# A change to a kernel

A Trainium2 kernel in raw Bass. Each change is traced through the code before it is run; then its result is given, and at the end why.

## The inputs

From the reference program:

~~~python
D_MODEL = 1024
BATCH = 1
SEQ = 256
DEPTH = 2
HEAD_DIM = 64
ROPE_THETA = 10000.0
A_HEADS = 8
A_CONFIGS = ((128, 1), (512, 4), (2048, 16))
B_HEADS = 8
B_KV_HEADS = 2
B_WINDOW = 128
C_HEADS = 8
IDX_HEADS = 8
IDX_DIM = 64
TOPK_MAX = 256
QUERY_BLOCK = 128
BAND_BLOCK = 128
D_FF = 2816
LN_EPS = 1e-5
DN_ALPHA = (2 * DEPTH) ** 0.25
DN_BETA = (8 * DEPTH) ** -0.25
A_W = A_HEADS * HEAD_DIM
B_QW = B_HEADS * HEAD_DIM
B_KW = B_KV_HEADS * HEAD_DIM
C_W = C_HEADS * HEAD_DIM
IN_SIZES = (A_W, A_W, A_W,
            B_QW, B_KW, B_KW,
            C_W, HEAD_DIM, HEAD_DIM,
            IDX_HEADS * IDX_DIM, IDX_DIM, IDX_HEADS,
            D_MODEL, D_MODEL, D_MODEL)
D_IN = sum(IN_SIZES)
D_ATTN = D_MODEL // 2
ATTN_HEADS = D_ATTN // HEAD_DIM
Q_BLOCK = 128
D_CONV = D_MODEL // 4
CONV_K = 3
D_POOL = D_MODEL // 4
POOL_WINDOWS = (2, 4, 8, 16)
POOL_GROUPS = len(POOL_WINDOWS)
POOL_GROUP_DIM = D_POOL // POOL_GROUPS
POOL_OUT_DIM = D_MODEL // POOL_GROUPS
def setup_inputs(seed=0):
    out = dict(first_inputs(seed))
    for name, value in second_inputs(seed + 1).items():
        if name != "x":
            out[name + "_2"] = value
    return out
def setup_inputs(seed=0):
    import zlib
    import numpy as np
    out = dict(_drawn_inputs(seed))
    spreads = {}
    factors = {'sink_b': 8.0, 'q_norm_g_2': 8.0, 'k_norm_g_2': 8.0, 'norm_ffn_g_2': 2.988}
    for name, (base, spread) in spreads.items():
        noise = np.random.default_rng([zlib.crc32(name.encode()), seed]).standard_normal(out[name].shape)
        drawn = base * np.exp(spread * noise) if base else spread * noise
        out[name] = __import__('jax').numpy.asarray(drawn.astype(out[name].dtype))
    for name, factor in factors.items():
        out[name] = (out[name] * factor).astype(out[name].dtype)
    return out
~~~

## The kernel

This version passes the check below. Parts that the changes do not touch are left out, as marked.

~~~python
from contextlib import ExitStack
import numpy as np
import concourse.bass as bass
from concourse import mybir
F32 = mybir.dt.float32
F32R = mybir.dt.float32r
I32 = mybir.dt.int32
ALU = mybir.AluOpType
ACT = mybir.ActivationFunctionType
AX = mybir.AxisListType.X
P = 128
SEQ, DM, LAYERS = 256, 1024, 2
TT = SEQ // P
KT = DM // P
HD = 64
HEADS = 8
DFF = 2816
PANEL = 512
FJ = DFF // 256
RING = 3
CH = 2048
# ... lines 22 to 30 left out
PHASES = ["ffn", "mix1", "ffn"] * LAYERS + ["mix2", "ffn"] * LAYERS
PH2 = 3 * LAYERS
CHUNKS = {"ffn": 3 * FJ, "mix1": 36, "mix2": 30}
BASE = [sum(CHUNKS[kind] for kind in PHASES[:ph]) for ph in range(len(PHASES) + 1)]
G = [base // RING for base in BASE]
# ... lines 36 to 42 left out
def two_pi_parts():
    rest, parts = 2 * np.pi, []
    for _ in range(4):
        step = 2.0 ** (np.floor(np.log2(rest)) - 7)
# ... lines 47 to 73 left out
def build_program(nc, d, out):
    with ExitStack() as ctx:
        def sem(name):
            return ctx.enter_context(nc.semaphore(name))
        def sb(name, shape, dt=F32, scope=ctx):
            return scope.enter_context(nc.sbuf_tensor(name, shape, dt))
        def bank(name):
            return ctx.enter_context(nc.psum_tensor(name, [P, PANEL], F32))
        A = [bank("bankA0"), bank("bankA1")]
        O = [bank(f"bankO{i}") for i in range(4)]
# ... lines 84 to 86 left out
        xT_hi = sb("xT_hi", [P, KT, SEQ], F32R)
        xT_lo = sb("xT_lo", [P, KT, SEQ], F32R)
        with ExitStack() as down:
            hT_hi = sb("hT_hi", [P, 2, SEQ], F32R, scope=down)
            hT_lo = sb("hT_lo", [P, 2, SEQ], F32R, scope=down)
            last_hi = sb("last_hi", [P, 2, SEQ], F32R, scope=down)
            last_lo = sb("last_lo", [P, 2, SEQ], F32R, scope=down)
            mid_hi = sb("mid_hi", [P, 2, SEQ], F32R, scope=down)
            mid_lo = sb("mid_lo", [P, 2, SEQ], F32R, scope=down)
# ... lines 96 to 117 left out
        oT_hi["A"] = sb("oT_hiA", [P, 4, SEQ], F32R)
        oT_lo["A"] = sb("oT_loA", [P, 4, SEQ], F32R)
# ... lines 120 to 201 left out
        lo_done = sem("lo_done")
        chunk_used = sem("chunk_used")
        x_ready = sem("x_ready")
        xT_psum = sem("xT_psum")
        xT_hi_done = sem("xT_hi_done")
        xT_lo_done = sem("xT_lo_done")
        gu_ready = sem("gu_ready")
# ... lines 209 to 214 left out
        acc_ready = sem("acc_ready")
# ... lines 216 to 218 left out
        gb_loaded = sem("gb_loaded")
# ... lines 220 to 277 left out
        def chunk_no(g, i):
            return g * RING + (i + 1)
# ... lines 280 to 288 left out
        for ph, kind in enumerate(PHASES):
            for i in range(CHUNKS[kind]):
                if i in OWN_SLOT[kind]:
# ... lines 292 to 294 left out
                    elif kind != "ffn" and i > 1:
# ... lines 296 to 301 left out
        def slot(ph, i):
            return slots[ph, i]
        def wait_slot(act, ph, i, used):
            if used is not None:
                act.wait_ge(chunk_used, used)
            elif (ph, i) in freed_by:
                act.wait_ge(chunk_used, freed_by[ph, i])
        def sp_chunk(sp, g, i, pieces):
            sp.wait_ge(lo_done, chunk_no(g, i))
# ... lines 311 to 316 left out
        def act_split(act, ph, g, i, n=CH, used=None):
            act.wait_ge(raw_loaded[i % RING], loaded(g, i))
            wait_slot(act, ph, i, used)
            act.activation(cut(W_HI[slot(ph, i)], n), cut(w_raw[:, i % RING, :], n), ACT.Copy).then_inc(hi_done, 1)
# ... lines 321 to 326 left out
        def act_part(act, i):
# ... lines 328 to 332 left out
            act.activation(W_HI[slot(0, h)][:, lo:hi], w_raw[:, h, lo:hi], ACT.Copy).then_inc(part_hi if i in EARLY_PARTS else hi_done, 1)
        def dve_part(dve, i):
# ... lines 335 to 339 left out
            dve.tensor_tensor(W_LO[slot(0, h)][:, lo:hi], w_raw[:, h, lo:hi], W_HI[slot(0, h)][:, lo:hi].bitcast(F32),
                              ALU.subtract).then_inc(part_lo if i in EARLY_PARTS else lo_done, 1)
        def dve_split(dve, ph, g, i, n=CH):
            dve.wait_ge(hi_done, chunk_no(g, i))
            dve.tensor_tensor(cut(W_LO[slot(ph, i)], n), cut(w_raw[:, i % RING, :], n), cut(W_HI[slot(ph, i)], n).bitcast(F32),
                              ALU.subtract).then_inc(lo_done, 1)
# ... lines 346 to 349 left out
        def pe_part(pe, at, dst, tok, k0, nk, first, last, hiT, loT, n=PANEL, col=0, pitch=PANEL):
            for t in range(nk):
                c = t * pitch + col
                mm = three(pe, dst[:, 0:n], hiT[:, k0 + t, tok * P:(tok + 1) * P],
                           loT[:, k0 + t, tok * P:(tok + 1) * P],
                           W_HI[at][:, c:c + n], W_LO[at][:, c:c + n],
                           first and t == 0, last and t == nk - 1)
            return mm
        def x_source(ph):
            return (hn, hn_ready, (ph - PH2) * 4) if ph >= PH2 and PHASES[ph] in ("mix2", "ffn") else (x, x_ready, ph * 4)
        def pe_transposes(pe, ph, tok, half):
            buf, ready, base = x_source(ph)
            pe.wait_ge(ready, base + 2 * tok + half + 1)
            if tok == 1:
                pe.wait_ge(xT_lo_done, ph * 4 + (half + 1))
            for q in range(4):
                kt = 4 * half + q
                mm = pe.transpose(T[half][:, q * P:(q + 1) * P], buf[:, tok, kt * P:(kt + 1) * P], ident)
# ... lines 368 to 374 stand in the diff
                pe_transposes(pe, ph + 1, 0, half)
        def idle_products(pe, count):
            for i in range(count):
                pe.matmul(A[1][:, :], hT_hi[:, 0, 0:P], hT_hi.rearrange("p k c -> p (k c)"), start=True, stop=True,
                          skip_group_check=True)
        def pe_start_panel(pe, g, banks, ready):
            for kt in range(KT):
# ... lines 382 to 386 left out
                elif t == 2:
                    pe.wait_ge(lo_done, chunk_no(g, h) + RING)
                for tok in range(TT):
                    mm = pe_part(pe, slot(0, h), banks[tok], tok, kt, 1, kt == 0, kt == KT - 1, xT_hi, xT_lo, col=t * PANEL)
                    if tok == 0 and kt == KT - 1:
                        mm.then_inc(ready, 1)
                if t == 3:
                    mm.then_inc(chunk_used, 1)
        def pe_first_panel(pe, ph, g, banks, ready, n=PANEL):
            for tok in range(TT):
                for h in range(2):
                    pe.wait_ge(xT_lo_done, ph * 4 + (2 * tok + h + 1))
                    pe.wait_ge(lo_done, chunk_no(g, h) + RING)
# ... lines 400 to 406 stand in the diff
                        mm.then_inc(chunk_used, 1)
                    elif h == 1:
                        mm.then_inc(ready, 1)
                if tok == 0:
                    pe_transposes(pe, ph, 1, 1)
        def act_xT(act, ph, tok, halves=(0, 1)):
            for half in halves:
                act.wait_ge(xT_psum, ph * 4 + (2 * tok + half + 1))
                act.activation(xT_hi[:, 4 * half:4 * half + 4, tok * P:(tok + 1) * P],
                               T[half].rearrange("p (k c) -> p k c", k=4), ACT.Copy).then_inc(xT_hi_done, 1)
        def act_start(act, part):
            act.wait_ge(xT_loaded[part], 16)
            o = (slice(None), slice(2 * part, 2 * part + 2), slice(None))
            act.activation(xT_hi[o], xT_raw[o], ACT.Copy).then_inc(xT_hi_done, 1)
        def dve_start(dve, part):
            dve.wait_ge(xT_hi_done, part + 1)
            o = (slice(None), slice(2 * part, 2 * part + 2), slice(None))
            dve.tensor_tensor(xT_lo[o], xT_raw[o], xT_hi[o].bitcast(F32), ALU.subtract).then_inc(xT_lo_done, 1)
        def dve_xT(dve, ph, tok, halves=(0, 1)):
            for half in halves:
                dve.wait_ge(xT_hi_done, ph * 4 + (2 * tok + half + 1))
                o = (slice(None), slice(4 * half, 4 * half + 4), slice(tok * P, (tok + 1) * P))
                dve.tensor_tensor(xT_lo[o], T[half].rearrange("p (k c) -> p k c", k=4),
                                  xT_hi[o].bitcast(F32), ALU.subtract).then_inc(xT_lo_done, 1)
        def sp_ffn(sp, ph, w_in, w_out, after_first=None):
            g = G[ph]
            def load_in(gg, i, k, h):
                v = w_raw[:, i % RING, :].rearrange("p (t s c) -> p t s c", t=4, s=2)
                sp_chunk(sp, gg, i, [(v[:, :, s, :], w_in[h, :, :, s, bass.ds(k * 256, 256)]) for s in range(2)])
            def load_out(gg, i, k):
                v = w_raw[:, i % RING, :].rearrange("p (t c) -> p t c", t=2)
                sp_chunk(sp, gg, i, [(v[:, t, :], w_out[bass.ds(k * 256 + t * P, P), :]) for t in range(2)])
# ... lines 439 to 450 left out
            if 0 < ph < PH2:
                sp_gain_bias(sp, ph, d["ln_g"][ph // 3, ph % 3, :], d["ln_b"][ph // 3, ph % 3, :])
            if ph < LAST and PHASES[ph + 1] == "mix2":
                sp.wait_ge(x_ready, ph * 4 + 4)
                sp.dma_start(mix_gain[:], d["norm_mix_g_2"][(ph + 1 - PH2) // 2].partition_broadcast(P)).then_inc(gain_loaded, 16)
            if ph == 0:
                for j in range(1, FJ - 1):
# ... lines 458 to 463 left out
                    elif j == 4:
                        sp.dma_start(wide[:, P + HD:], d["c_wide"][:, P + HD:]).then_inc(masks_loaded, 16)
                    elif j == 5:
                        sp.dma_start(gb[:, 0, :], d["ln_g"][0, 0, :].partition_broadcast(P)).then_inc(gb_loaded, 16)
                    elif j == 6:
                        sp.dma_start(gb[:, 1, :], d["ln_b"][0, 0, :].partition_broadcast(P)).then_inc(gb_loaded, 16)
            else:
                with sp.Fori(1, FJ - 1) as j:
# ... lines 472 to 474 left out
            load_out(g, 32, FJ - 1)
        H_STEPS = 2 * FJ
        HT_STEPS = FJ + 1
        def pe_ffn(pe, ph):
            g, f = G[ph], FFNS.index(ph)
            def down_half(i, tok, n, first, last, hi, lo):
                return pe_part(pe, slot(ph, i), O[2 * tok + n], tok, 0, 2, first, last, hi, lo, col=n * PANEL, pitch=DM)
            def down(i, tok, first, last, hi, lo):
                for n in range(2):
                    mm = down_half(i, tok, n, first, last, hi, lo)
                return mm
            def gate_up_half(gg, i, h):
                pe.wait_ge(lo_done, chunk_no(gg, i + h) + RING)
                for tok in range(TT):
                    mm = pe_part(pe, slot(ph, i + h), A[tok], tok, 4 * h, 4, h == 0, h == 1, xT_hi, xT_lo)
                    if h == 1 and tok == 0:
                        mm.then_inc(gu_ready, 1)
                mm.then_inc(chunk_used, 2 if i + h == 29 else 1)
            def gate_up(gg, i):
                for h in range(2):
                    gate_up_half(gg, i, h)
            def h_transposes(k, toks=range(TT), to=0):
                for tok in toks:
                    pe.wait_ge(h_ready, f * H_STEPS + (2 * k + tok + 1))
                    for t in range(2):
                        mm = pe.transpose(T[to][:, (2 * t + tok) * P:(2 * t + tok + 1) * P],
                                          h_sb[:, tok * 256 + t * P:tok * 256 + (t + 1) * P], ident)
# ... lines 502 to 507 stand in the diff
                pe_first_panel(pe, ph, g, O[0:2], gu_ready)
            gate_up_half(g, 2, 0)
            if ph == 0:
                pe.wait_ge(consts_loaded, 16)
            h_transposes(0)
            gate_up_half(g, 2, 1)
            hT_made(1)
            pe.wait_ge(lo_done, chunk_no(g, 4) + RING)
            for tok in range(TT):
                mm = down(4, tok, True, False, hT_hi, hT_lo)
            mm.then_inc(chunk_used, 1)
            with pe.Fori(1, FJ - 4) as j:
                h_transposes(j)
                gate_up(g + j, 2)
                hT_made(j + 1)
                pe.wait_ge(lo_done, chunk_no(g + j, 4) + RING)
                for tok in range(TT):
                    mm = down(4, tok, False, False, hT_hi, hT_lo)
                mm.then_inc(chunk_used, 1)
            h_transposes(FJ - 4)
            gate_up(g, 23)
            hT_made(FJ - 3)
            pe.wait_ge(lo_done, chunk_no(g, 25) + RING)
            for tok in range(TT):
                mm = down(25, tok, False, False, hT_hi, hT_lo)
            mm.then_inc(chunk_used, 1)
            h_transposes(FJ - 3)
            gate_up(g, 26)
            hT_made(FJ - 2)
# ... lines 537 to 542 stand in the diff
            pe.wait_ge(lo_done, chunk_no(g, 31) + RING)
            down(31, 0, False, False, mid_hi, mid_lo)
            h_transposes(FJ - 1, (1,), 1)
            hT_made(FJ)
            pe.wait_ge(lo_done, chunk_no(g, 32) + RING)
            for n in range(2):
                down_half(32, 0, n, False, True, last_hi, last_lo).then_inc(acc_ready, 1)
            down(28, 1, False, False, hT_hi, hT_lo)
# ... lines 551 to 568 stand in the diff
                        act.wait_ge(chunk_used, chunk_no(gg, i) + RING)
                    if banks is A:
                        act.wait_ge(h_ready, f * H_STEPS + (2 * k + tok - 1))
                    act.activation(th_sb[:, tok * 256:(tok + 1) * 256], banks[tok][:, 0:256], ACT.Tanh,
                                   scale=0.5).then_inc(th_ready, 1)
            def hT(k, dst):
                act.wait_ge(hT_psum, f * HT_STEPS + (k + 1))
                act.activation(dst[:], T[0].rearrange("p (k c) -> p k c", k=2), ACT.Copy).then_inc(hT_hi_done, 1)
            def last_hT(tok):
                act.wait_ge(hT_psum, f * HT_STEPS + (FJ + tok))
                act.activation(last_hi[:, :, tok * P:(tok + 1) * P], hT_cols(T[tok], tok), ACT.Copy).then_inc(hT_hi_done, 1)
            tanh(0, O, g, 1)
            act_split(act, ph, g, 4)
            hT(0, hT_hi)
            act_split(act, ph, g, 5)
            tanh(1, A, g, 3)
            act_split(act, ph, g, 6)
            hT(1, hT_hi)
            with act.Fori(1, FJ - 4) as j:
                act_split(act, ph, g + j, 4, used=chunk_no(g + j, 4))
                act_split(act, ph, g + j, 5, used=chunk_no(g + j, 5))
                tanh(j + 1, A, g + j, 3)
                act_split(act, ph, g + j, 6, used=chunk_no(g + j, 6))
                hT(j + 1, hT_hi)
            act_split(act, ph, g, 25)
            act_split(act, ph, g, 26)
            tanh(FJ - 3, A, g, 24)
            act_split(act, ph, g, 27)
            hT(FJ - 3, hT_hi)
            if before_last is not None:
                before_last()
            for i in range(28, 31):
                act_split(act, ph, g, i)
            tanh(FJ - 2, A, g, 27)
            act_split(act, ph, g, 31)
# ... lines 604 to 617 stand in the diff
                    dve.scalar_tensor_tensor(th_sb[:, c], th_sb[:, c], 1.0, banks[tok][:, 0:256], ALU.add,
                                             ALU.mult).then_inc(t1_done, 1)
                    dve.wait_ge(t1_done, n)
                    dve.scalar_tensor_tensor(h_sb[:, c], th_sb[:, c], h_scale, banks[tok][:, 256:512], ALU.mult,
                                             ALU.mult).then_inc(h_ready, 1)
            def hT(k, hi, lo):
# ... lines 624 to 626 left out
            def last_hT(tok):
                dve.wait_ge(hT_hi_done, f * HT_STEPS + (FJ + tok))
                c = slice(tok * P, (tok + 1) * P)
                dve.tensor_tensor(last_lo[:, :, c], hT_cols(T[tok], tok), last_hi[:, :, c].bitcast(F32),
                                  ALU.subtract).then_inc(hT_lo_done, 1)
            dve_split(dve, ph, g, 2)
            dve_split(dve, ph, g, 3)
            step(0, O)
            dve_split(dve, ph, g, 4)
            hT(0, hT_hi, hT_lo)
            dve_split(dve, ph, g, 5)
            step(1, A)
            dve_split(dve, ph, g, 6)
            hT(1, hT_hi, hT_lo)
            if angles is not None:
                angles[0](dve)
            with dve.Fori(1, FJ - 4) as j:
                dve_split(dve, ph, g + j, 4)
                dve_split(dve, ph, g + j, 5)
                step(j + 1, A)
                dve_split(dve, ph, g + j, 6)
                hT(j + 1, hT_hi, hT_lo)
            dve_split(dve, ph, g, 25)
            dve_split(dve, ph, g, 26)
            step(FJ - 3, A)
            if angles is not None:
                angles[1](dve)
            dve_split(dve, ph, g, 27)
            hT(FJ - 3, hT_hi, hT_lo)
            for i in range(28, 31):
                dve_split(dve, ph, g, i)
            step(FJ - 2, A)
# ... lines 659 to 664 stand in the diff
            prefetch(1)
            last_hT(1)
        FFN_BANKS, MIX_BANKS = [O[0:2], O[2:4]], [[O[0], A[0]], [O[1], A[1]]]
        LN_STEPS = 7
        def banks_of(ph):
            return FFN_BANKS if PHASES[ph] == "ffn" else MIX_BANKS
        def wait_bank(dve, ph, tok, n):
            ends = BASE[ph + 1] + RING
            if tok == 0:
                dve.wait_ge(acc_ready, ACC_BEFORE[ph] + n + 1)
            elif n == 1:
                dve.wait_ge(chunk_used, ends)
            elif PHASES[ph] == "ffn":
                dve.wait_ge(acc_ready, ACC_BEFORE[ph] + 3)
            else:
                dve.wait_ge(chunk_used, ends - 1)
        def ln_add(dve, ph, tok, n):
            wait_bank(dve, ph, tok, n)
            xs = x[:, tok, n * PANEL:(n + 1) * PANEL]
            dve.scalar_tensor_tensor(xs, xs, DN_ALPHA, banks_of(ph)[tok][n][:, :], ALU.mult,
                                     ALU.add).then_inc(ln_step[tok], 1)
        def ln_stats(dve, ph, tok, n):
            dve.wait_ge(ln_step[tok], ph * LN_STEPS + 2 * n + 1)
            dve.bn_stats(stats[:, tok, n, :], x[:, tok, n * PANEL:(n + 1) * PANEL]).then_inc(ln_step[tok], 1)
        def ln_sum(dve, ph, tok, n):
            ln_add(dve, ph, tok, n)
            ln_stats(dve, ph, tok, n)
        def ln_variance(dve, ph, tok):
            dve.wait_ge(ln_step[tok], ph * LN_STEPS + 4)
# ... lines 694 to 705 stand in the diff
                dve.scalar_tensor_tensor(x[:, tok, c], x[:, tok, c], rstd[:, tok, 0:1], gb[:, 1, c],
                                         ALU.mult, ALU.add).then_inc(x_ready, 1)
        def pool_rstd(pool, no, tok):
            pool.wait_ge(var_ready, no)
            pool.tensor_tensor(rstd[:, tok, 0:1], var_eps[:, tok, 0:1], minus_half[:, 0:1], ALU.pow).then_inc(rstd_ready, 1)
        def sp_gain_bias(sp, ph, gain, bias):
            sp.wait_ge(x_ready, ph * 4 + 4)
            sp.dma_start(gb[:, 0, :], gain.partition_broadcast(P)).then_inc(gb_loaded, 16)
            sp.dma_start(gb[:, 1, :], bias.partition_broadcast(P)).then_inc(gb_loaded, 16)
        SMALL = [O[2], O[3], T[0], T[1]]
# ... lines 716 to 729 left out
        jobs1 += [("score", "A", u) for u in range(6)] + value_jobs("A")
# ... lines 731 to 733 left out
        Q_OF = {"A": qa_T, "B": qb_T, "C": qc_T}
# ... lines 735 to 737 left out
        def m_banks(i):
            return A if i % 2 == 0 else O[0:2]
# ... lines 740 to 756 left out
        def sp_mix1(sp, ph, l):
            g = G[ph]
# ... lines 759 to 780 left out
        def pe_common(pe, M, ph, l, ml):
            g = G[ph]
# ... lines 783 to 791 left out
            def panel_part(i, h, tok, k0=0, nk=4, n=PANEL):
                chunk = M.last_chunk(i) - 1 + h
                if k0 == 0 and tok == 0:
                    pe.wait_ge(lo_done, chunk_no(g, chunk) + RING)
                if k0 == 0 and h == 0 and i >= 2:
                    pe.wait_ge(M.m_free[i % 2][tok], l * M.m_uses[i % 2] + i // 2)
                mm = pe_part(pe, slot(ph, chunk), m_banks(i)[tok], tok, 4 * h + k0, nk, h == 0 and k0 == 0,
                             h == 1 and k0 + nk == 4, xT_hi, xT_lo, n, col=k0 * PANEL)
                if k0 + nk == 4:
                    if tok == 1:
                        mm.then_inc(chunk_used, 1)
                    elif h == 1:
# ... lines 804 to 810 left out
            def values(n):
                for u, (tile, heads) in enumerate(UNITS):
# ... lines 813 to 817 left out
                    if u in (3, 5):
                        tile = u // 5
                        b, dst = take(("oT", n, tile))
                        for pair in range(HEADS // 2):
                            if tile == 0 and pair == 0:
                                freed(("pT", n, 1))
                            elif tile == 1 and pair in (0, 2):
                                freed(("pT", n, 3 + pair))
                            for kk in range(tile + 1):
                                for parity in range(2):
                                    h = 2 * pair + parity
                                    v = {"A": va[:, kk, h * 64:h * 64 + 64], "D": va[:, kk, h * 64:h * 64 + 64],
# ... lines 830 to 836 left out
            def branch_tile(i, n, tok):
                ch = M.last_chunk(i)
                pe.wait_ge(M.m_free[i % 2][tok], l * M.m_uses[i % 2] + i // 2)
                return pe_part(pe, slot(ph, ch), m_banks(i)[tok], tok, 0, 4, True, True, oT_hi[n], oT_lo[n])
            def branch(i, n, half, between=None):
                pe.wait_ge(lo_done, chunk_no(g, M.last_chunk(i)) + RING)
# ... lines 843 to 845 left out
                if between:
                    between()
                branch_tile(i, n, 1).then_inc(chunk_used, 1)
# ... lines 849 to 855 left out
            def out_product(n, chunk, tok):
                par = (M.total + n) % 2
                if tok == 0:
                    pe.wait_ge(lo_done, chunk_no(g, chunk) + RING)
# ... lines 860 to 862 left out
                mm = pe_part(pe, slot(ph, chunk), m_banks(par)[tok], tok, 0, 4, True, False, xT_hi, xT_lo)
                if tok == 1:
                    mm.then_inc(chunk_used, 1)
            def out_products(chunk):
                def end(tok, n):
                    if tok == 0:
                        pe.wait_ge(lo_done, chunk_no(g, chunk + 2 + n) + RING)
                    mm = pe_part(pe, slot(ph, chunk + 2 + n), m_banks(M.total + n)[tok], tok, 4, 4, False, True, xT_hi, xT_lo)
                    mm.then_inc(chunk_used if tok == 1 else acc_ready, 1)
# ... lines 872 to 882 left out
                next_transposes(pe, ph, 0)
                end(1, 1)
                next_transposes(pe, ph, 1)
            return take, freed, panel, panel_half, panel_part, values, branch, merged_transposes, out_products
        def pe_mix1(pe, ph, l):
            g = G[ph]
# ... lines 889 to 891 left out
            def rope_transposes(r, toks=range(TT)):
                for tok in toks:
# ... lines 894 to 898 left out
            def scores(kind, n, pairs):
                for first in pairs:
# ... lines 901 to 903 left out
                    for at in range(len(evens)):
                        for parity, (b, dst) in enumerate(pair):
                            h = evens[at] + parity
                            half = slice(64 * parity, 64 * parity + 64)
                            q = qi_T if n is None else Q_OF[n]
                            k = {None: kx_T[half, 3, 0:keys], "C": kx_T[half, 2, 0:keys],
                                 "B": kx_T[half, h // 4, 0:keys], "A": ka_T[half, h // 2, 0:keys]}[n]
# ... lines 911 to 973 left out
        def act_common(act, M, ph, l):
# ... lines 975 to 979 left out
            def panel_wait(i, tok):
                if (i, tok) in M.ready_no:
                    act.wait_ge(M.panel_ready, l * M.panels + M.ready_no[i, tok])
                else:
                    act.wait_ge(chunk_used, chunk_no(g, M.last_chunk(i)) + RING)
# ... lines 985 to 1023 left out
        def act_mix1(act, ph, l, prefetch):
# ... lines 1025 to 1033 left out
            for tok in range(TT):
                panel_wait(0, tok)
                act.activation(misc[:, tok, :], A[tok][:, 0:MISC_W], ACT.Copy).then_inc(M.m_free[0][tok], 1)
# ... lines 1037 to 1056 left out
            for tok in range(TT):
                panel_wait(6, tok)
                act.activation(va[:, tok, :], A[tok][:, :], ACT.Copy).then_inc(M.m_free[0][tok], 1)
# ... lines 1060 to 1072 left out
            exps("A")
# ... lines 1074 to 1141 left out
        def dve_common(dve, M, ph, l, ml):
# ... lines 1143 to 1150 left out
            def panel_wait(i, tok):
                if (i, tok) in M.ready_no:
                    dve.wait_ge(M.panel_ready, l * M.panels + M.ready_no[i, tok])
                else:
                    dve.wait_ge(chunk_used, chunk_no(g, M.last_chunk(i)) + RING)
# ... lines 1156 to 1189 left out
            def merged_lo(half, toks=range(TT)):
                for tok in toks:
# ... lines 1192 to 1194 left out
                    dve.scalar_tensor_tensor(xT_lo[o], src.rearrange("p (k c) -> p k c", k=4), 0.5,
                                             xT_hi[o].bitcast(F32), ALU.mult, ALU.subtract).then_inc(M.w_free[b], 1)
            return ready, splits, panel_wait, normalise, o_split, merge, merged_lo
        def dve_mix1(dve, ph, l, prefetch):
# ... lines 1199 to 1207 left out
            step = [0]
# ... lines 1209 to 1211 left out
            def stepped_wait():
                dve.wait_ge(acc_step, l * ACC_STEPS + step[0])
# ... lines 1214 to 1229 left out
            def stepped_before(back):
                dve.wait_ge(acc_step, l * ACC_STEPS + step[0] - back)
# ... lines 1232 to 1327 left out
        def act_head(act, ph, tok):
            for n in range(2):
                act.wait_ge(x_ready, ph * 4 + 2 * tok + n + 1)
                c = slice(n * PANEL, (n + 1) * PANEL)
                act.activation(hn[:, tok, c], x[:, tok, c], ACT.Square, scale=DM ** -0.5,
                               accum_out=sum_sq[:, tok, n:n + 1]).then_inc(row_sq[tok], 1)
        def head_variance(dve, ph, tok):
            dve.wait_ge(row_sq[tok], (ph - PH2) * 2 + 2)
            dve.scalar_tensor_tensor(var_eps[:, tok, 0:1], sum_sq[:, tok, 0:1], RMS_EPS, sum_sq[:, tok, 1:2], ALU.add,
                                     ALU.add).then_inc(var_ready, 1)
        def head_apply(dve, ph, tok, gain, rstd_no):
            dve.wait_ge(rstd_ready, rstd_no)
            if tok == 0:
                dve.wait_ge(gain_loaded, (ph - PH2) * 16 + 16)
# ... lines 1342 to 1389 left out
        def pe_mix2(pe, ph, l):
# ... lines 1391 to 1426 left out
            def channel_panel(i, halves=(0, 1)):
                for h in halves:
                    pe.wait_ge(lo_done, chunk_no(g, 2 * i + h) + RING)
# ... lines 1430 to 1440 left out
                    mm.then_inc(chunk_used, 1)
            def pool_product():
                pe.wait_ge(lo_done, chunk_no(g, POOL_CHUNK) + RING)
                pe.wait_ge(pool_lo_done, l + 1)
                for i in (9, 10):
                    half = slice(64 * (i - 9), 64 * (i - 9) + 64)
                    for tok in range(TT):
# ... lines 1448 to 1454 left out
                        mm.then_inc(*((M.panel_ready, 1) if i == 9 or tok == 0 else (chunk_used, 1)))
            def conv_product():
                pe.wait_ge(lo_done, chunk_no(g, CONV_CHUNK) + RING)
                pe.wait_ge(conv_lo_done, l + 1)
                for i in (11, 12):
                    for tok in range(TT):
# ... lines 1461 to 1463 left out
                        mm.then_inc(*((M.panel_ready, 1) if i == 11 or tok == 0 else (chunk_used, 1)))
# ... lines 1465 to 1512 left out
        def act_mix2(act, ph, l, prefetch):
# ... lines 1514 to 1533 left out
            for tok in range(TT):
                panel_wait(2, tok)
                act.activation(va[:, tok, :], A[tok][:, :], ACT.Copy).then_inc(M.m_free[0][tok], 1)
# ... lines 1537 to 1544 left out
            act.activation(u_pad[:, :, LAG:], A[1].rearrange("p (c s) -> p c s", c=2), ACT.Copy).then_inc(M.m_free[0][1], 1)
# ... lines 1546 to 1631 left out
        def dve_mix2(dve, ph, l, prefetch):
            g = G[ph]
# ... lines 1634 to 1644 left out
            def transposed(r, toks=range(TT)):
                for tok in toks:
# ... lines 1647 to 1689 left out
            def convolve():
# ... lines 1691 to 1694 left out
                dve.tensor_tensor(z_pad[:, :, 2:], A[0].rearrange("p (c s) -> p c s", c=2), cx_sb,
# ... lines 1696 to 1699 left out
                for j in range(4):
                    for c in range(2):
# ... lines 1702 to 1705 left out
                        elif j < 3:
# ... lines 1707 to 1765 left out
            prefetch(0)
# ... lines 1767 to 1797 left out
        LAST = len(PHASES) - 1
        def ffn_weights(ph):
            names = ("w_ffn_in_2", "w_ffn_out_2") if ph >= PH2 else (("ffn1_in", "ffn1_out") if ph % 3 == 0 else ("ffn2_in", "ffn2_out"))
            l = (ph - PH2) // 2 if ph >= PH2 else ph // 3
            return (d[names[0]][l].rearrange("(h t p) (s f) -> h p t s f", p=P, t=4, s=2), d[names[1]][l])
        def act_first_split(act, ph, h):
            if ph <= LAST:
                act_split(act, ph, G[ph], h, MISC_W if PHASES[ph] == "mix1" else CH)
        def dve_first_split(dve, ph, h):
            if ph <= LAST:
                dve_split(dve, ph, G[ph], h, MISC_W if PHASES[ph] == "mix1" else CH)
        def act_entry(act, ph):
            if ph >= PH2:
                act_head(act, ph, 0)
            act_split(act, ph, G[ph], 2)
            act_xT(act, ph, 0)
            if ph >= PH2:
                act_head(act, ph, 1)
            act_split(act, ph, G[ph], 3)
            act_xT(act, ph, 1)
        def dve_entry_normed(dve, ph):
            ln_sum(dve, ph - 1, 0, 0)
            ln_sum(dve, ph - 1, 0, 1)
            ln_variance(dve, ph - 1, 0)
            ln_apply(dve, ph - 1, 0, ph * 2 - 1)
            ln_sum(dve, ph - 1, 1, 0)
            dve_xT(dve, ph, 0, (0,))
            ln_sum(dve, ph - 1, 1, 1)
            ln_variance(dve, ph - 1, 1)
# ... lines 1827 to 1846 stand in the diff
        def dve_entry_summed(dve, ph):
            gain = mix_gain if PHASES[ph] == "mix2" else gb[:, 0, :]
            dve_tail(dve, ph - 1, 0, 0)
            dve_tail(dve, ph - 1, 0, 1)
            head_variance(dve, ph, 0)
            head_apply(dve, ph, 0, gain, ph * 2 + 1)
# ... lines 1853 to 1855 left out
            dve_xT(dve, ph, 0, (0,))
            dve_tail(dve, ph - 1, 1, 1)
            dve_xT(dve, ph, 0, (1,))
            head_variance(dve, ph, 1)
            head_apply(dve, ph, 1, gain, ph * 2 + 2)
            dve_xT(dve, ph, 1)
        block = ctx.enter_context(nc.Block())
        @block.sync
        def _(sp):
# ... lines 1865 to 1873 left out
            for ph, kind in enumerate(PHASES):
                if kind == "ffn":
                    sp_ffn(sp, ph, *ffn_weights(ph), first_loads if ph == 0 else None)
                elif kind == "mix1":
                    sp_mix1(sp, ph, ph // 3)
                else:
                    sp_mix2(sp, ph, (ph - PH2) // 2)
            for tok in range(TT):
                for n in range(2):
                    c = slice(n * PANEL, (n + 1) * PANEL)
                    sp.wait_ge(x_ready, (LAST + 1) * 4 + 2 * tok + n + 1)
# ... lines 1885 to 1887 left out
        def _(pe):
            pe.sem_inc(chunk_used, RING)
# ... lines 1890 to 1892 left out
            for ph, kind in enumerate(PHASES):
                if kind == "ffn":
                    pe_ffn(pe, ph)
                elif kind == "mix1":
                    pe_mix1(pe, ph, ph // 3)
                else:
                    pe_mix2(pe, ph, (ph - PH2) // 2)
        @block.scalar
        def _(act):
            def load_piece(part):
                o = (slice(None), slice(2 * part, 2 * part + 2), slice(None))
# ... lines 1904 to 1917 left out
            act_split(act, 0, 0, 2)
            act_split(act, 0, 0, 3)
            for ph, kind in enumerate(PHASES):
                def prefetch(h, ph=ph):
                    act_first_split(act, ph + 1, h)
                if kind == "ffn":
                    act_ffn(act, ph, prefetch, (lambda: act_tables(act)) if ph == 0 else None)
                else:
                    if kind == "mix1":
# ... lines 1927 to 1933 stand in the diff
            dve.sem_inc(lo_done, RING)
            dve.memset(hT_hi.rearrange("p k c -> p (k c)").bitcast(F32), 1.0).then_inc(ones_set, 1)
            dve_start(dve, 0)
            dve_part(dve, 0)
            dve_part(dve, 1)
            for part in range(1, 4):
                dve_start(dve, part)
                dve_part(dve, part + 1)
            for ph, kind in enumerate(PHASES):
                def prefetch(h, ph=ph):
                    dve_first_split(dve, ph + 1, h)
                if kind == "ffn":
                    dve_ffn(dve, ph, 0.25 if ph < PH2 else 0.5, prefetch, (dve_angles, dve_angles_end) if ph == 0 else None)
                else:
                    if kind == "mix1":
                        dve_mix1(dve, ph, ph // 3, prefetch)
                    else:
                        dve_mix2(dve, ph, (ph - PH2) // 2, prefetch)
                if ph == 0:
# ... lines 1953 to 1961 stand in the diff
                    dve_tail(dve, LAST, tok, n)
        @block.gpsimd
        def _(pool):
            pool.memset(minus_half[:], -0.5).then_inc(half_set, 1)
            pool.wait_ge(x_loaded, 16 * TT)
            pool.sem_inc(x_ready, 4)
            pool.wait_ge(half_set, 1)
            pool.wait_ge(setup_act, 3)
            for ph, kind in enumerate(PHASES):
                if ph == PH2:
# ... lines 1972 to 1974 left out
                elif ph:
                    for tok in range(TT):
                        pool_rstd(pool, (ph - 1) * 2 + tok + 1 if ph < PH2 else ph * 2 + tok + 1, tok)
                if kind == "mix1":
                    pool_mix1(pool, ph // 3)
                elif kind == "mix2":
                    pool_mix2(pool, ph, (ph - PH2) // 2)
# ... lines 1982 to 1999 left out
~~~

## The check

Each version is built for the chip and then run in the instruction-level simulator with its race detector on. The run must end, and the outputs must be finite and agree with the reference within bounds. A version can fail by a data race, a semaphore race, a deadlock, NaN or inf, wrong values, a read of memory that it has not written, or a refusal by the build. The simulator fills memory that was never written with NaN and refuses most reads of bytes that still belong to an earlier tile.

## Change 1, to the kernel above

~~~diff
--- before.py
+++ after.py
@@ -368,7 +368,7 @@
             mm.then_inc(xT_psum, 1)
         def keep_busy(pe, count):
             for i in range(count):
-                pe.matmul(O[3][:, :], xT_hi[:, 0, 0:P], xT_hi[:, 0:4, 0:P], start=True, stop=True,
+                pe.matmul(A[1][:, :], xT_hi[:, 0, 0:P], xT_hi[:, 0:4, 0:P], start=True, stop=True,
                           skip_group_check=True)
         def next_transposes(pe, ph, half):
             if ph < LAST:
@@ -400,7 +400,7 @@
                     pe_part(pe, slot(ph, h), banks[tok], tok, 4 * h, 2, h == 0, False, xT_hi, xT_lo, n)
                     if tok == 0 and h == 1:
                         if ph == PH2:
-                            keep_busy(pe, 12)
+                            keep_busy(pe, 6)
                         pe_transposes(pe, ph, 1, 0)
                     mm = pe_part(pe, slot(ph, h), banks[tok], tok, 4 * h + 2, 2, False, h == 1, xT_hi, xT_lo, n, col=2 * PANEL)
                     if tok == 1:
@@ -502,6 +502,35 @@
                 mm.then_inc(hT_psum, 1)
             def hT_made(count):
                 pe.wait_ge(hT_lo_done, f * HT_STEPS + count)
+            def gate_up_token(tok):
+                for h in range(2):
+                    pe.wait_ge(lo_done, chunk_no(g, 29 + h) + RING)
+                    mm = pe_part(pe, slot(ph, 29 + h), A[tok], tok, 4 * h, 4, h == 0, h == 1, xT_hi, xT_lo)
+                    if tok == 1:
+                        mm.then_inc(chunk_used, 2 - h)
+                    elif h == 1:
+                        mm.then_inc(gu_ready, 1)
+            def token_by_token():
+                gate_up_token(0)
+                hT_made(FJ - 1)
+                pe.wait_ge(lo_done, chunk_no(g, 31) + RING)
+                down_half(31, 0, 0, False, False, mid_hi, mid_lo)
+                h_transposes(FJ - 1, (0,))
+                down_half(31, 0, 1, False, False, mid_hi, mid_lo)
+                hT_made(FJ)
+                pe.wait_ge(lo_done, chunk_no(g, 32) + RING)
+                for n in range(2):
+                    down_half(32, 0, n, False, True, last_hi, last_lo).then_inc(acc_ready, 1)
+                gate_up_token(1)
+                down(28, 1, False, False, hT_hi, hT_lo)
+                h_transposes(FJ - 1, (1,), 1)
+                down_half(31, 1, 0, False, False, mid_hi, mid_lo)
+                next_transposes(pe, ph, 0)
+                down_half(31, 1, 1, False, False, mid_hi, mid_lo).then_inc(chunk_used, 1)
+                hT_made(FJ + 1)
+                down_half(32, 1, 0, False, True, last_hi, last_lo).then_inc(acc_ready, 1)
+                next_transposes(pe, ph, 1)
+                down_half(32, 1, 1, False, True, last_hi, last_lo).then_inc(chunk_used, 1)
             if ph == 0:
                 pe_start_panel(pe, g, O[0:2], gu_ready)
             else:
@@ -537,6 +566,9 @@
             pe.wait_ge(lo_done, chunk_no(g, 28) + RING)
             down(28, 0, False, False, hT_hi, hT_lo)
             h_transposes(FJ - 2)
+            if ph + 1 == PH2:
+                token_by_token()
+                return
             gate_up(g, 29)
             hT_made(FJ - 1)
             h_transposes(FJ - 1, (0,))
@@ -551,18 +583,15 @@
             down(31, 1, False, False, mid_hi, mid_lo).then_inc(chunk_used, 1)
             hT_made(FJ + 1)
             down_half(32, 1, 0, False, True, last_hi, last_lo).then_inc(acc_ready, 1)
-            if ph + 1 != PH2:
-                next_transposes(pe, ph, 0)
+            next_transposes(pe, ph, 0)
             down_half(32, 1, 1, False, True, last_hi, last_lo).then_inc(chunk_used, 1)
-            if ph + 1 == PH2:
-                next_transposes(pe, ph, 0)
             next_transposes(pe, ph, 1)
         def hT_cols(buf, tok):
             return buf.rearrange("p (k c) -> p k c", k=2)[:, :, tok * P:(tok + 1) * P]
         def act_ffn(act, ph, prefetch, before_last=None):
             g, f = G[ph], FFNS.index(ph)
-            def tanh(k, banks, gg, i):
-                for tok in range(TT):
+            def tanh(k, banks, gg, i, toks=range(TT)):
+                for tok in toks:
                     if tok == 0:
                         act.wait_ge(gu_ready, f * FJ + (k + 1))
                     else:
@@ -604,14 +633,27 @@
             act_split(act, ph, g, 32)
             hT(FJ - 2, mid_hi)
             prefetch(0)
+            if ph + 1 == PH2:
+                tanh(FJ - 1, A, g, 30, (0,))
+                last_hT(0)
+                prefetch(1)
+                act_head(act, PH2, 0)
+                tanh(FJ - 1, A, g, 30, (1,))
+                act_split(act, PH2, G[PH2], 2)
+                last_hT(1)
+                act_xT(act, PH2, 0)
+                act_head(act, PH2, 1)
+                act_split(act, PH2, G[PH2], 3)
+                act_xT(act, PH2, 1)
+                return
             tanh(FJ - 1, A, g, 30)
             last_hT(0)
             prefetch(1)
             last_hT(1)
         def dve_ffn(dve, ph, h_scale, prefetch, angles=None):
             g, f = G[ph], FFNS.index(ph)
-            def step(k, banks):
-                for tok in range(TT):
+            def step(k, banks, toks=range(TT)):
+                for tok in toks:
                     n = f * H_STEPS + (2 * k + tok + 1)
                     c = slice(tok * 256, (tok + 1) * 256)
                     dve.wait_ge(th_ready, n)
@@ -659,6 +701,12 @@
             dve_split(dve, ph, g, 31)
             dve_split(dve, ph, g, 32)
             hT(FJ - 2, mid_hi, mid_lo)
+            if ph + 1 == PH2:
+                step(FJ - 1, A, (0,))
+                last_hT(0)
+                prefetch(0)
+                dve_entry_both(dve, PH2, lambda: step(FJ - 1, A, (1,)), lambda: prefetch(1), lambda: last_hT(1))
+                return
             prefetch(0)
             step(FJ - 1, A)
             last_hT(0)
@@ -694,12 +742,19 @@
             dve.bn_aggr(mean_var[:, tok, :], stats[:, tok, :, :].rearrange("p a b -> p (a b)")).then_inc(ln_step[tok], 1)
             dve.wait_ge(ln_step[tok], ph * LN_STEPS + 5)
             dve.tensor_scalar(var_eps[:, tok, 0:1], mean_var[:, tok, 1:2], LN_EPS, None, ALU.add).then_inc(var_ready, 1)
-        def ln_apply(dve, ph, tok, rstd_no):
-            dve.wait_ge(gb_loaded, ph * 32 + 32)
-            for n in range(2):
+        def ln_apply(dve, ph, tok, rstd_no, both_centred=False):
+            def centred(n):
                 c = slice(n * PANEL, (n + 1) * PANEL)
                 dve.scalar_tensor_tensor(x[:, tok, c], x[:, tok, c], mean_var[:, tok, 0:1], gb[:, 0, c],
                                          ALU.subtract, ALU.mult).then_inc(ln_step[tok], 1)
+            dve.wait_ge(gb_loaded, ph * 32 + 32)
+            if both_centred:
+                centred(0)
+                centred(1)
+            for n in range(2):
+                c = slice(n * PANEL, (n + 1) * PANEL)
+                if not both_centred:
+                    centred(n)
                 if n == 0:
                     dve.wait_ge(rstd_ready, rstd_no)
                 dve.wait_ge(ln_step[tok], ph * LN_STEPS + 6 + n)
@@ -1827,20 +1882,21 @@
             dve_xT(dve, ph, 0, (1,))
             ln_apply(dve, ph - 1, 1, ph * 2)
             dve_xT(dve, ph, 1)
-        def dve_entry_both(dve, ph):
+        def dve_entry_both(dve, ph, last_step, chunk_1, last_hT):
             ln_sum(dve, ph - 1, 0, 0)
             ln_sum(dve, ph - 1, 0, 1)
             ln_variance(dve, ph - 1, 0)
-            ln_apply(dve, ph - 1, 0, ph * 2 - 1)
+            ln_apply(dve, ph - 1, 0, ph * 2 - 1, True)
             head_variance(dve, ph, 0)
-            ln_add(dve, ph - 1, 1, 0)
+            last_step()
             head_apply(dve, ph, 0, mix_gain, ph * 2)
-            ln_stats(dve, ph - 1, 1, 0)
-            dve_xT(dve, ph, 0, (0,))
+            chunk_1()
+            last_hT()
+            dve_xT(dve, ph, 0)
+            ln_sum(dve, ph - 1, 1, 0)
             ln_sum(dve, ph - 1, 1, 1)
-            dve_xT(dve, ph, 0, (1,))
             ln_variance(dve, ph - 1, 1)
-            ln_apply(dve, ph - 1, 1, ph * 2 + 1)
+            ln_apply(dve, ph - 1, 1, ph * 2 + 1, True)
             head_variance(dve, ph, 1)
             head_apply(dve, ph, 1, mix_gain, ph * 2 + 2)
             dve_xT(dve, ph, 1)
@@ -1927,7 +1983,7 @@
                         act_mix1(act, ph, ph // 3, prefetch)
                     else:
                         act_mix2(act, ph, (ph - PH2) // 2, prefetch)
-                if ph < LAST:
+                if ph < LAST and ph + 1 != PH2:
                     act_entry(act, ph + 1)
         @block.vector
         def _(dve):
@@ -1953,9 +2009,7 @@
                     dve.wait_ge(x_ready, 4)
                 if ph + 1 < PH2:
                     dve_entry_normed(dve, ph + 1)
-                elif ph + 1 == PH2:
-                    dve_entry_both(dve, ph + 1)
-                elif ph < LAST:
+                elif PH2 <= ph < LAST:
                     dve_entry_summed(dve, ph + 1)
             for tok in range(TT):
                 for n in range(2):
~~~

### Trace

1. Hunks in order.
- `keep_busy`: dummy matmul output moves from bank `O[3]` to `A[1]`.
- `pe_first_panel`: `keep_busy` count 12 to 6 at `ph == PH2`.
- `pe_ffn`: new `gate_up_token` and `token_by_token`; touch `A`, `O`, `T`, `xT_hi/lo`, `chunk_used`, `gu_ready`, `acc_ready`, `xT_psum`.
- `pe_ffn` calls them for ph = 5 (PH2 = 6) and returns; the old tail loses its branches.
- `tanh` and `step` gain `toks`.
- `act_ffn`: the entry of phase 6 is interleaved into the tail of phase 5.
- `dve_ffn`: calls `dve_entry_both` with three callbacks.
- `ln_apply`: `both_centred` issues both centring ops first.
- `dve_entry_both`: reordered.
- Main loops: `act_entry` and the old `dve_entry_both` call are skipped for ph = 5.

2. Counts. Let B = BASE[5] = 33+36+33+33+36 = 171, FJ = 11. After `gate_up(g, 26)` `chunk_used` is B+28+3 = B+31. Old tail: +2, +1, +1, +1, ending at B+36. New tail: `gate_up_token(1)` gives `2 - h`, so +2 (B+33) and +1 (B+34), then chunk 31 (B+35) and chunk 32 (B+36). The total equals `ends = BASE[6] + RING` = 204+3 = 207 = B+36. `tanh(FJ-1, A, g, 30, (1,))` waits for `chunk_no(g,30)+RING` = B+34, a value reached exactly. `acc_ready` gets three increments and `gu_ready` one, unchanged.

3. New orders around the boundary.
PE: gu(0), down 31/0/0, hT(10, tok 0), down 31/0/1, down 32/0, gu(1), down 28/1, hT(10, tok 1) into `T[1]`, down 31/1/0, `next_transposes(0)` into `T[0]`, down 31/1/1, down 32/1/0, `next_transposes(1)` into `T[1]`, down 32/1/1, phase 6.
ACT: split(6,0), tanh tok 0, `last_hT(0)`, split(6,1), head 0, tanh tok 1, split(6,2), `last_hT(1)`, xT tok 0, head 1, split(6,3), xT tok 1.
DVE: step tok 0, `last_hT(0)`, split(6,0), LN tok 0, head variance, step tok 1, head apply 0, split(6,1), `last_hT(1)`, xT tok 0, LN tok 1.

4. Can the early splits block ACT? `prefetch(0)` and `prefetch(1)` now stand before the tanh of token 1, and `wait_slot` waits on `freed_by[ph, i]`. `prefetch(0)` precedes tanh of token 0: if its slot needed B+32 or more, PE could not reach `gate_up_token(1)`, since `h_transposes(FJ-1,(0,))` needs that tanh. `prefetch(1)` follows `last_hT(0)`; `gate_up_token(1)` needs only `hT_made(FJ)`, met by DVE `last_hT(0)`, so any value up to B+34 is reachable. In the old order `prefetch(1)` preceded `last_hT(1)`, with B+35 reachable (down 31/1 came before `hT_made(FJ+1)`). In the new order B+35 lies behind `h_transposes(FJ-1,(1,),1)`, which needs the tanh after `prefetch(1)`. `act_split(PH2, 2)` now precedes `last_hT(1)`: B+35 is reachable there only through `next_transposes(0)`, and B+36 is not reachable, because down 32/1 needs `hT_made(FJ+1)`. The lines that build `slots` and `freed_by` (280 to 301) are left out, so these values cannot be formed.

5. Raw ring. `sp_chunk` for phase 6 chunk i waits `lo_done >= 204+i+1`; `lo_done` starts at 3, so chunk 2 needs the split of global chunk 203 (phase 5 chunk 32), done before the tail. Chunk 3 needs DVE split(6,0), issued early. `hi_done` order stays 0, 1, 2, 3. DVE split(6,1) waits on ACT split(6,1), which precedes head 0, already awaited by `head_variance`. No cycle here.

6. LN chain for token 0. `ln_sum` waits `acc_ready` 1 and 2, given before `gate_up_token(1)`. `var_ready` order: LN tok 0 (11th), head tok 0 (12th), LN tok 1 (13th), head tok 1 (14th), as `rstd_no` 11, 12, 13, 14 expects; the Pool lines for `ph == PH2` are left out. ACT head 0 waits `x_ready` 25 and 26, from `ln_apply` tok 0, which needs no later ACT work. DVE step tok 1 waits `th_ready`, from tanh tok 1, which needs B+34 from PE. That chain closes. In `both_centred`, `ln_step` reaches 5 with `bn_aggr`, waited for in `ln_variance`; the centring ops give 6 and 7, waited for at `6 + n`.

7. Bank `T[0]`. `h_transposes(FJ-1,(0,))` follows `hT_made(FJ-1)`, so earlier readers are done. `next_transposes(0)` overwrites all of `T[0]`; its last readers, `last_hT(0)` on ACT and DVE, are covered by `hT_made(FJ)`. It waits `hn_ready >= 1`, given by head apply 0, which follows step tok 1 and needs nothing later on PE.

8. Bank `T[1]`. `h_transposes(..,(1,),1)` writes it after `h_ready`; `next_transposes(1)` follows `hT_made(FJ+1)`, which covers both `last_hT(1)` readers. The reader chain is ACT then DVE through `hT_hi_done`.

9. Does `act_xT(PH2, 0)` overwrite `xT_hi` under a reader? Half 0 waits `xT_psum` 25, raised by the last transpose of `next_transposes(0)`, issued after `gate_up_token(1)`. The Trainium skill, "PSUM — Partial Sum Buffer", states that matmuls start and complete in program order, so both gate-up reads are finished. `xT_lo` follows through `xT_hi_done`.

10. `keep_busy` on `A[1]`. Last readers of `A[1]` are tanh tok 1 and step tok 1. PE has waited on `h_ready` for tok 1 in `h_transposes`, which follows both DVE reads and the tanh. In phase 6 the first panel uses `m_banks(0) = A`: token 0 accumulates in `A[0]`, and `keep_busy` runs at tok 0, h 1, before token 1 opens `A[1]` with `h == 0` as first. The banks differ, so the open group in `A[0]` keeps its bits. It reads `xT_hi[:, 0:4, 0:P]`, covered by `xT_lo_done` 25 and 26; ACT then writes only token 1 columns. The move off `O[3]` matters: `ln_sum` tok 1 now runs after `dve_xT` tok 0 and may still read `O[3]`.

11. Could phase 6 write `O` banks while LN tok 1 reads `O[2]`, `O[3]`? Token 1 of the first panel needs `xT_lo_done` 27, from the final `dve_xT`, after LN tok 1. Every later PE instruction is behind that wait. `A[0]` is rewritten after `h_ready` of tok 0 was awaited.

12. `gate_up_token(0)` writes `A[0]` after `h_transposes(FJ-2)`, which waited both `h_ready` of step 9. `h_sb` tok 1 is rewritten behind B+34, after its transposes. ACT head 0 writes `hn` early; `hn` is declared in left-out lines, so an overlap with `hT_hi` or `mid_hi`, read by PE later in this order, cannot be tested. ACT head 0 does not wait for down 28/1. `hT_hi` and its siblings sit in the closed `down` scope, so their bytes are reused by later tensors, but which ones is not printed.

13. PE tail cycle check. `hT_made(FJ+1)` needs DVE `last_hT(1)`, behind ACT split(6,2) and `hT_psum`. `next_transposes(1)` needs `hn_ready` 2, already given. DVE xT half 1 needs only that. ACT head 1 needs LN tok 1, which needs B+36, issued without further waits. `act_split(PH2,3)` stands before xT tok 1, as in `act_entry`.

14. Weighing. No printed line yields a fault: counts match, banks `T[0]`, `T[1]`, `A[1]` are each closed by a wait. Open points are the slot-free values of the early splits (a possible deadlock) and the placement of `hn` (a possible race), both in left-out lines. The riskiest printed new access is `keep_busy` into `A[1]`, closed by the `h_ready` wait in `h_transposes(FJ - 1, (1,), 1)`. The forecast is a pass, with moderate confidence.

Verdict before the run: it passes the check (chance of passing: 62 in 100).

### Result

The version passed the check. It also gave the right result on a Trainium2 chip.

## Why change 1 passed

A near version failed with a data race:

~~~text
PsumBankConflict: PSUM bank conflict (core 0): PE WRITE(bankO3) and the earlier DVE READ(bankO3) both use PSUM bank 5, partitions 0-31, and nothing orders them: the earlier instruction is DVE instruction #909 and engine PE is only synchronized with DVE instructions through #906.
[cut]
~~~

From that version to this one (the hunks that bear on the fault; 9 others are left out):

~~~diff
--- before.py
+++ after.py
@@ -369,5 +369,5 @@
         def keep_busy(pe, count):
             for i in range(count):
-                pe.matmul(O[3][:, :], xT_hi[:, 0, 0:P], xT_hi[:, 0:4, 0:P], start=True, stop=True,
+                pe.matmul(A[1][:, :], xT_hi[:, 0, 0:P], xT_hi[:, 0:4, 0:P], start=True, stop=True,
                           skip_group_check=True)
         def next_transposes(pe, ph, half):
@@ -394,7 +394,4 @@
                     mm.then_inc(chunk_used, 1)
         def pe_first_panel(pe, ph, g, banks, ready, n=PANEL):
-            if ph == PH2:
-                pe.wait_ge(xT_hi_done, ph * 4 + 1)
-                keep_busy(pe, 13)
             for tok in range(TT):
                 for h in range(2):
@@ -403,4 +400,6 @@
                     pe_part(pe, slot(ph, h), banks[tok], tok, 4 * h, 2, h == 0, False, xT_hi, xT_lo, n)
                     if tok == 0 and h == 1:
+                        if ph == PH2:
+                            keep_busy(pe, 6)
                         pe_transposes(pe, ph, 1, 0)
                     mm = pe_part(pe, slot(ph, h), banks[tok], tok, 4 * h + 2, 2, False, h == 1, xT_hi, xT_lo, n, col=2 * PANEL)
@@ -504,4 +503,33 @@
             def hT_made(count):
                 pe.wait_ge(hT_lo_done, f * HT_STEPS + count)
+            def gate_up_token(tok):
+                for h in range(2):
+                    pe.wait_ge(lo_done, chunk_no(g, 29 + h) + RING)
+                    mm = pe_part(pe, slot(ph, 29 + h), A[tok], tok, 4 * h, 4, h == 0, h == 1, xT_hi, xT_lo)
+                    if tok == 1:
+                        mm.then_inc(chunk_used, 2 - h)
+                    elif h == 1:
+                        mm.then_inc(gu_ready, 1)
+            def token_by_token():
+                gate_up_token(0)
+                hT_made(FJ - 1)
+                pe.wait_ge(lo_done, chunk_no(g, 31) + RING)
+                down_half(31, 0, 0, False, False, mid_hi, mid_lo)
+                h_transposes(FJ - 1, (0,))
+                down_half(31, 0, 1, False, False, mid_hi, mid_lo)
+                hT_made(FJ)
+                pe.wait_ge(lo_done, chunk_no(g, 32) + RING)
+                for n in range(2):
+                    down_half(32, 0, n, False, True, last_hi, last_lo).then_inc(acc_ready, 1)
+                gate_up_token(1)
+                down(28, 1, False, False, hT_hi, hT_lo)
+                h_transposes(FJ - 1, (1,), 1)
+                down_half(31, 1, 0, False, False, mid_hi, mid_lo)
+                next_transposes(pe, ph, 0)
+                down_half(31, 1, 1, False, False, mid_hi, mid_lo).then_inc(chunk_used, 1)
+                hT_made(FJ + 1)
+                down_half(32, 1, 0, False, True, last_hi, last_lo).then_inc(acc_ready, 1)
+                next_transposes(pe, ph, 1)
+                down_half(32, 1, 1, False, True, last_hi, last_lo).then_inc(chunk_used, 1)
             if ph == 0:
                 pe_start_panel(pe, g, O[0:2], gu_ready)
@@ -1831,16 +1883,19 @@
             ln_apply(dve, ph - 1, 1, ph * 2)
             dve_xT(dve, ph, 1)
-        def dve_entry_both(dve, ph):
+        def dve_entry_both(dve, ph, last_step, chunk_1, last_hT):
             ln_sum(dve, ph - 1, 0, 0)
             ln_sum(dve, ph - 1, 0, 1)
             ln_variance(dve, ph - 1, 0)
-            ln_apply(dve, ph - 1, 0, ph * 2 - 1)
+            ln_apply(dve, ph - 1, 0, ph * 2 - 1, True)
             head_variance(dve, ph, 0)
+            last_step()
             head_apply(dve, ph, 0, mix_gain, ph * 2)
+            chunk_1()
+            last_hT()
+            dve_xT(dve, ph, 0)
             ln_sum(dve, ph - 1, 1, 0)
             ln_sum(dve, ph - 1, 1, 1)
             ln_variance(dve, ph - 1, 1)
-            ln_apply(dve, ph - 1, 1, ph * 2 + 1, lambda: dve_xT(dve, ph, 0, (0,)))
-            dve_xT(dve, ph, 0, (1,))
+            ln_apply(dve, ph - 1, 1, ph * 2 + 1, True)
             head_variance(dve, ph, 1)
             head_apply(dve, ph, 1, mix_gain, ph * 2 + 2)
~~~

The weak point is `keep_busy`, whose `start=True` matmuls overwrite a whole bank. The rule comes from the Trainium skill, "PSUM — Partial Sum Buffer": two engines on one bank and quadrant need a semaphore between them. The message applies the same rule.

In the near version `keep_busy(pe, 13)` wrote `O[3]` behind only `pe.wait_ge(xT_hi_done, ph * 4 + 1)`, a ScalarE semaphore. `O[3]` is `FFN_BANKS[1][1]`, read in `ln_sum(dve, ph - 1, 1, 1)`, likely #909. PE's last wait on DVE was likely `hn_ready` from `head_apply` of token 0 (#906), which leaves the add and the stats of half 0 between them.

The kernel before the change also wrote `O[3]`, but behind `xT_lo_done` 26, raised by `dve_xT(dve, ph, 0, (1,))` after that `ln_sum`. The change puts `dve_xT(dve, ph, 0)` ahead of both sums of token 1, so that cover is gone; keeping `O[3]` would likely give the same conflict (not run).

The line that holds is the move to `A[1][:, :]`. Its last readers, tanh and `step` of token 1, precede the `h_ready` value that PE awaits in `h_transposes(FJ - 1, (1,), 1)`. The chip run gave the right result.

The trace in hindsight. The forecast was right. Step 10 decided it: it closed `A[1]` by the `h_ready` wait and saw that `O[3]` loses its cover once `ln_sum` of token 1 follows `dve_xT` of token 0.

Left-out lines: step 10 took "the first panel uses `m_banks(0) = A`" without the call in `pe_mix2` being printed. Steps 4, 6 and 12 left open `freed_by`, the Pool lines for `ph == PH2` and the placement of `hn`. The run ended with no deadlock and no race reported, which answers those three doubts for the check; the one chip run agreed in its result.

To carry over. When VectorE work is reordered around a phase boundary or a warm-up matmul is moved, find the last reader of the PSUM bank that the dummy matmul writes, and check that a semaphore PE has already waited on is raised after that read.
